# A change to a kernel

A Trainium2 kernel in raw Bass. Each change is traced through the code before it is run; then its result is given, and at the end why.

## The inputs

From the reference program:

~~~python
D_MODEL = 1024
BATCH = 1
SEQ = 256
DEPTH = 2
MEM_LEN = 256
EPS = 1e-6
N_BRANCH = 4
BRANCH_W = 256
CONV_W = 3
GLA_HEADS = 4
GLA_DK = 64
GLA_DV = 64
GLA_RANK = 16
GLA_TAU = 16.0
GLA_CHUNK = 64
S5_GROUP = 16
S5_GROUPS = BRANCH_W // S5_GROUP
S5_STATE = 64
S5_DT_MIN = 1e-3
S5_DT_MAX = 1e-1
DSA_HEADS = 4
DSA_HEAD_DIM = 64
IDX_HEADS = 8
IDX_DIM = 32
DSA_TOPK = 256
Q_BLOCK = 128
ROPE_THETA = 500000.0
ROPE_FRAC = 4
X_HEADS = 4
X_HEAD_DIM = 128
N_GROUPS = 4
EXPERTS_PER_GROUP = 4
N_EXPERTS = N_GROUPS * EXPERTS_PER_GROUP
TOPK_IN_GROUP = 2
D_FF_EXPERT = 512
IN_SPLITS = (
    BRANCH_W, BRANCH_W, BRANCH_W,
    GLA_HEADS * GLA_DK, GLA_HEADS * GLA_DK, GLA_HEADS * GLA_DV,
    GLA_HEADS * GLA_DV, GLA_RANK,
    BRANCH_W,
    DSA_HEADS * DSA_HEAD_DIM, DSA_HEAD_DIM, DSA_HEAD_DIM,
    IDX_HEADS * IDX_DIM, IDX_DIM, IDX_HEADS,
    N_BRANCH * D_MODEL,
)
D_IN = sum(IN_SPLITS)
kernel_name = 'hybrid_gated_conv_gla_s5_dsa_hmoe'
~~~

The reference program's inputs, by name, type and shape:

~~~text
x: float32 [1, 256, 1024]
mem: float32 [1, 256, 1024]
positions: int32 [1, 256]
norm_mix: float32 [2, 1024]
w_in: float32 [2, 1024, 6840]
conv_w: float32 [2, 3, 256]
conv_b: float32 [2, 256]
gla_a_up: float32 [2, 16, 256]
gla_a_b: float32 [2, 256]
gla_norm: float32 [2, 256]
s5_lambda_re: float32 [2, 16, 64]
s5_lambda_im: float32 [2, 16, 64]
s5_log_dt: float32 [2, 16]
s5_b_re: float32 [2, 16, 64, 16]
s5_b_im: float32 [2, 16, 64, 16]
s5_c_re: float32 [2, 16, 16, 64]
s5_c_im: float32 [2, 16, 16, 64]
s5_d: float32 [2, 256]
s5_w_glu: float32 [2, 256, 256]
s5_b_glu: float32 [2, 256]
w_branch: float32 [2, 4, 256, 1024]
w_out: float32 [2, 1024, 1024]
norm_cross: float32 [2, 1024]
w_cq: float32 [2, 1024, 512]
w_ckv: float32 [2, 1024, 1024]
w_co: float32 [2, 512, 1024]
norm_ffn: float32 [2, 1024]
w_route_group: float32 [2, 1024, 4]
b_route_group: float32 [2, 4]
w_route_expert: float32 [2, 1024, 16]
b_route_expert: float32 [2, 16]
w_e_gate: float32 [2, 16, 1024, 512]
w_e_up: float32 [2, 16, 1024, 512]
w_e_down: float32 [2, 16, 512, 1024]
norm_mem: float32 [1024]
norm_final: float32 [1024]
~~~

## The kernel

This version passes the check below. Parts that the changes do not touch are left out, as marked.

~~~python
from contextlib import ExitStack
import numpy as np
import concourse.bass as bass
from concourse import mybir
# ... lines 5 to 10 stand in the diff
D = 1024
S = 256
TB = S // P
KD = D // P
L = 2
EPS = 1e-6
W = 256
PI = float(np.pi)
# ... lines 19 to 21 left out
NS = 3
SLOT = KD * 512
N_EXP = 16
# ... lines 25 to 28 left out
         "g4", "g5", "g6", "g7", "br23", "wo0", "wo1", "cq", "co"]
MIX_COLS = {"m5": (D_K, GATES), "m3": (S_U, D_K), "m1": (C_C, G_K), "m2": (G_K, G_R),
            "m4": (G_R, S_U), "m0": (C_H, C_C)}
# ... lines 32 to 38 stand in the diff
    params=1, sp_in=1, sp_out=1, sp2_in=1, sp2_out=1, bt_mm=1, ct_mm=1, bc_ev=2, b2_ready=1,
    u_mm=1, st_ready=1, dl_mm=3, dl_ev=3, mx=2, ex=2, p_ready=1, pt_mm=3, pt_ev=3,
    o_mm=2, o_sq=2, o_ms=1, o_rt=1, o_done=1, sr=1, od_mm=1, od_ev=1, ybt_mm=1, ybt_ev=1,
    e_in=1, e_tab=1, bu_mm=8, bu_ev=8, zin=8, z_out=8, xs=8, yk=8, s5y=1, gelu=1, glu_mm=1, glu_ev=1, yc=1,
# ... lines 43 to 50 stand in the diff
    with ExitStack() as ctx:
        def sb(name, shape, dt=F32):
            return ctx.enter_context(nc.sbuf_tensor(name, shape, dt))
        sems = {}
        def sem(name):
            if name not in sems:
                sems[name] = ctx.enter_context(nc.semaphore(name))
            return sems[name]
        bank = [ctx.enter_context(nc.psum_tensor(f"bank{i}", [P, 512], F32)) for i in range(8)]
        ring = sb("ring", [P, NS, SLOT])
        x = sb("x", [P, TB, D])
# ... lines 62 to 74 stand in the diff
        mc_j = sb("mc_j", [P, 1], I32)
        pos_i = sb("pos_i", [P, TB], I32)
        pos_f = sb("pos_f", [P, TB])
# ... lines 78 to 83 left out
        g_fm = sb("g_fm", [P, 4, KD])
# ... lines 85 to 91 left out
        s5_c = sb("s5_c", [P, 2, 2, 64])
        s5_d = sb("s5_d", [P, 2])
        b_glu = sb("b_glu", [P, 2])
# ... lines 95 to 100 stand in the diff
        ki4 = sb("ki4", [P, TB, 4, 32])
        rp = sb("rp", [P, 4, TB, 32])
        qTd = sb("qTd", [P, 2, S])
# ... lines 104 to 112 left out
        pT = sb("pT", [P, 3, 4, P])
# ... lines 114 to 136 left out
        E = sb("E", [P, 2, 8, S])
# ... lines 138 to 148 left out
        Ef = E[:].rearrange("p r t s -> p (r t s)")
        qTx = Ef[:, 0:1024].rearrange("p (h s) -> p h s", h=4)
        oTx = Ef[:, 1024:2048].rearrange("p (h s) -> p h s", h=4)
# ... lines 152 to 165 stand in the diff
                self.e, self.name, self.n, self.l, self.base = eng, name, 0, None, 0
                self.own = sem(name + "_steps")
            def link(self, ins):
                ins.then_inc(self.own, 1)
                self.n += 1
                self.e.wait_ge(self.own, self.base + self.n)
                if self.name in ("pool", "pe"):
                    self.settle()
            def enter(self, l, stride):
                self.l, self.before, self.stride = l, self.n, stride
                self.base, self.n = l * stride + self.n, 0
            def leave(self):
                assert self.n < self.stride, (self.name, self.n)
                self.e.sem_inc(self.own, self.stride - self.n)
                self.base, self.n, self.l = L * self.stride + self.before, 0, None
            def done(self, ins, name, times=1):
                ins.then_inc(sem(name), 1)
                produced[name] = produced.get(name, 0) + times
            def need(self, name, k):
                per = PER[name]
                l = self.l if self.l is not None else L
# ... lines 187 to 206 stand in the diff
                return ap.rearrange("o (p k) n -> p (o k) n", p=P)
            one = bass.ds(l, 1)
            if name in MIX_COLS:
                a, b = MIX_COLS[name]
                return k_tiles(w_in[one, :, a:b]), KD, b - a
            if name[0] == "g":
                a = GATES + int(name[1:]) * 512
                return k_tiles(w_in[one, :, a:a + 512]), KD, 512
            if name.startswith("ckv"):
                a = int(name[3]) * 512
                return k_tiles(T["w_ckv"][one, :, a:a + 512]), KD, 512
            if name.startswith("br"):
                i = int(name[2])
                return T["w_branch"][one, i:i + 2].rearrange("o i (j p) n -> p (o i j) n", p=P), 4, D
            if name.startswith("wo"):
                a = int(name[2]) * 512
                return k_tiles(T["w_out"][one, :, a:a + 512]), KD, 512
            if name == "cq":
                return k_tiles(T["w_cq"][one]), KD, 512
            if name == "co":
                return T["w_co"][one].rearrange("o (h p) n -> p (o h) n", p=P), 4, D
        def slot(s, k, n):
            return ring[:, s, 0:k * n].rearrange("p (k n) -> p k n", n=n)
        block = ctx.enter_context(nc.Block())
        @block.sync
        def _(sp_):
            q = Order(sp_, "sp")
            sp_.dma_start(x[:], T["x"].rearrange("o (t p) n -> p (o t) n", p=P)).then_inc(sem("x_loaded"), 16)
# ... lines 235 to 249 stand in the diff
        @block.tensor
        def _(pe):
            q = Order(pe, "pe")
            mm = nc.tensor.matmul
            tr = nc.tensor.transpose
            def chunk(i):
                s = slot_of[i]
                pe.wait_ge(ld[s], q.l * (16 * loads[s]) + 16 * nth[i])
                return s
            def tokens_major(dst, src, w, nk):
                for k in range(nk):
                    ins = mm(dst, src(k), w(k), start=(k == 0), stop=(k == nk - 1))
                return ins
            def transposes(need_h):
                for t in range(TB):
# ... lines 265 to 267 left out
                    for j in range(4):
                        for k in (2 * j, 2 * j + 1):
                            for tb in range(TB):
# ... lines 271 to 277 stand in the diff
            for j in range(4):
                for k in (2 * j, 2 * j + 1):
                    for tb in range(TB):
                        ins = tr(bank[4 + j][:, (k % 2) * S + tb * P:(k % 2) * S + tb * P + P],
                                 h[:, tb, k::KD], ident[:])
                ins.then_inc(sem("m_tp_mm"), 1)
            pe.wait_ge(sem("m_tp_v"), 4)
            with pe.Fori(0, L) as l:
# ... lines 286 to 289 left out
                def feature_major(dst, s, n, c0, m=P, src=hT):
                    w = slot(s, KD, n)
                    for k in range(KD):
                        ins = mm(dst, w[:, k, c0:c0 + m], src[:, k, :], start=(k == 0), stop=(k == KD - 1))
# ... lines 294 to 302 left out
                pe.sem_inc(sem("used"), 1) if False else None
                mark = []
                def used(ins):
                    pass
                q.need("mix_mm", 2)
                q.done(pe, "used") if False else pe.sem_inc(sem("used"), 1)
# ... lines 309 to 316 left out
                pe.sem_inc(sem("used"), 1)
# ... lines 318 to 323 left out
                pe.sem_inc(sem("used"), 1)
# ... lines 325 to 332 left out
                pe.sem_inc(sem("used"), 1)
# ... lines 334 to 341 left out
                pe.sem_inc(sem("used"), 1)
# ... lines 343 to 349 left out
                pe.sem_inc(sem("used"), 1)
                def gates(g):
# ... lines 352 to 362 left out
                    pe.sem_inc(sem("used"), 1)
# ... lines 364 to 476 left out
                for u, b in ((0, 6), (1, 7), (2, 4)):
                    if b == 4:
                        q.need("o_done", 1)
                    for hd in range(4):
                        src = dl[:, 0, hd * P:hd * P + P] if u == 0 else \
# ... lines 482 to 496 left out
                def cross_keys():
# ... lines 498 to 504 left out
                    pe.sem_inc(sem("used"), 1)
                def cross_values():
# ... lines 507 to 511 left out
                    pe.sem_inc(sem("used"), 1)
# ... lines 513 to 546 left out
                def merge(i):
                    src = (yaT, ybT, ycT, ydT)[i]
# ... lines 549 to 563 left out
                    if i % 2:
                        q.need("mg_mm", i * 4 + 4)
                        pe.sem_inc(sem("used"), 1)
# ... lines 567 to 581 left out
                for nh in range(2):
# ... lines 583 to 591 left out
                    pe.sem_inc(sem("used"), 1)
# ... lines 593 to 601 left out
                pe.sem_inc(sem("used"), 1)
# ... lines 603 to 626 left out
                w = slot(s, 4, D)
                for tb in range(TB):
                    for nh in range(2):
                        for hd in range(4):
                            ins = mm(bank[tb * 2 + nh][:], oTx[:, hd, tb * P:tb * P + P],
                                     w[:, hd, nh * 512:nh * 512 + 512], start=(hd == 0), stop=(hd == 3))
                        q.done(ins, "cy_mm")
                q.need("cy_mm", 4)
                pe.sem_inc(sem("used"), 1)
# ... lines 636 to 638 left out
                for tb in range(TB):
                    for k in range(KD):
                        ins = mm(bank[0][:, tb * 20:tb * 20 + 20], hT[:, k, tb * P:tb * P + P], w_rt[:, k, :],
                                 start=(k == 0), stop=(k == KD - 1))
# ... lines 643 to 677 stand in the diff
            q = Order(act, "act")
            A = nc.scalar.activation
            def copy(dst, src, **kw):
                return A(dst, src, ACT.Copy, **kw)
            act.wait_ge(sem("mem_loaded"), 16)
            for tb in range(TB):
                A(kTx[:].rearrange("p a b -> p (a b)"), h[:, tb, :], ACT.Square,
# ... lines 685 to 687 left out
            A(st[:, 2, :], st[:, 1, :], ACT.Sqrt).then_inc(sem("m_root"), 1)
            act.wait_ge(sem("ang_ready"), 1)
            A(rope_cs[:, 1].rearrange("p t f -> p (t f)"), rr[:, 0, :], ACT.Sin).then_inc(sem("rope_ready"), 1)
            A(rope_cs[:, 0].rearrange("p t f -> p (t f)"), rr[:, 1, :], ACT.Sin).then_inc(sem("rope_ready"), 1)
# ... lines 692 to 708 left out
            with act.Fori(0, L) as l:
# ... lines 710 to 807 left out
                for b in range(2):
                    q.need("cq_mm", b + 1)
                    q.done(copy(qTx[:, 2 * b:2 * b + 2, :].rearrange("p a b -> p (a b)"), bank[b][:]), "cq_ev")
                q.need("cmx", 1)
                for tb in range(TB):
                    for hd in range(4):
                        ins = A(px[:, tb, hd, :], bank[4 + 2 * tb + hd // 2][:, (hd % 2) * S:(hd % 2) * S + S], ACT.Exp,
                                bias=cst[:, 0, tb, hd:hd + 1], scale=128 ** -0.5, accum_out=cst[:, 1, tb, hd:hd + 1])
                q.done(ins, "cex")
                for n in (1, 3):
                    q.need("cpt_mm", n + 1)
                    q.done(copy(pTx[:, n // 2, 2:4, :].rearrange("p a b -> p (a b)"), bank[n][:]), "cpt_a")
                for hp in range(2):
                    q.need("co_mm", hp + 1)
                    q.done(copy(oTx[:, 2 * hp:2 * hp + 2, :].rearrange("p a b -> p (a b)"), bank[4 + hp][:]), "co_ev")
                q.need("cy_ev", 4)
                norm_stats(2)
                norm_evacuate(3, 2)
# ... lines 826 to 837 stand in the diff
            act.wait_ge(sem("f_meansq"), 1)
            A(st[:, 2, :], st[:, 1, :], ACT.Sqrt).then_inc(sem("f_root"), 1)
        @block.gpsimd
        def _(pool):
            q = Order(pool, "pool")
            g = nc.gpsimd
            def load(dst, src, name):
                pool.dma_start(dst, src, allow_slow_non_contiguous=True).then_inc(sem(name), 16)
            load(h[:], T["mem"].rearrange("o (t p) n -> p (o t) n", p=P), "mem_loaded")
            load(pos_i[:], T["positions"].rearrange("o (t p) -> p (o t)", p=P), "pos_loaded")
            load(g_fm[:, 3, :], T["norm_mem"].rearrange("(p k) -> p k", p=P), "gm_loaded")
            q.link(g.memset(ident[:], 0.0))
# ... lines 850 to 855 stand in the diff
                                   base=-64, pattern=[[0, 64]], channel_multiplier=1))
            q.link(g.memset(cneg[:], 0.0))
            q.link(g.affine_select(out=cneg[:], in_=cneg[:], compare_op=ALU.is_ge, fill=NEG, base=0,
                                   pattern=[[-1, P]], channel_multiplier=1))
# ... lines 860 to 864 left out
            q.link(g.memset(mask_b[64:128, 1:2], 1.0))
            g.memset(junk[:], 0.0)
# ... lines 867 to 873 stand in the diff
                def par(dst, src):
                    load(dst, src, "par_loaded")
                par(g_fm[:, 0, :], fm(T["norm_mix"]))
                for i, n in enumerate(("s5_lambda_re", "s5_lambda_im")):
                    par(lam[:, i, :], T[n][one].rearrange("o (t g) s -> (g s) (o t)", g=2))
                for g2 in range(2):
                    par(lam[64 * g2:64 * g2 + 64, 2, :],
                        T["s5_log_dt"][one].rearrange("o (t g) -> g (o t)", g=2)[g2:g2 + 1].broadcast_to([64, 8]))
                for i, n in enumerate(("s5_b_re", "s5_b_im")):
                    par(s5_b[:, i], T[n][one].rearrange("o (t g) s c -> (g s) (o t) c", g=2))
                for i, n in enumerate(("s5_c_re", "s5_c_im")):
                    par(s5_c[:, i], T[n][one].rearrange("o (a g) c s -> (g c) (o a) s", a=2))
                par(g_fm[:, 1, :], fm(T["norm_cross"]))
                par(g_fm[:, 2, :], fm(T["norm_ffn"]))
                par(conv_w[:], T["conv_w"][one].rearrange("o k (j p) -> p (o k) j", p=P))
                par(conv_b[:], jp(T["conv_b"]))
# ... lines 890 to 939 left out
                for t in range(8):
# ... lines 941 to 943 left out
                    g.tensor_tensor(gel[:], zo, bc(E[:, 0:1, t, :], [P, 2, S]), ALU.mult)
                    q.link(g.tensor_tensor(ycT[:], zo, bc(E[:, 1:2, t, :], [P, 2, S]), ALU.mult))
                    q.link(g.tensor_tensor(xb[:, t % 2, 0, :], gel[:, 0, :], ycT[:, 1, :], ALU.subtract))
                    q.done(g.tensor_tensor(xb[:, t % 2, 1, :], gel[:, 1, :], ycT[:, 0, :], ALU.add), "xs")
                    q.need("xs", t + 1)
                for n in range(16):
                    i, tb, nh = n // 4, (n // 2) % 2, n % 2
                    q.need("mg_ev", n + 1)
                    src = gs[:, tb, i % 2, nh * 512:nh * 512 + 512]
                    dst_ = h[:, tb, nh * 512:nh * 512 + 512]
                    if i == 0:
                        q.done(g.tensor_copy(dst_, src), "mg_add")
# ... lines 956 to 963 stand in the diff
            q = Order(dve, "dve")
            v = nc.vector
# ... lines 966 to 974 stand in the diff
            for i in range(8):
                v.memset(invf[:, i:i + 1], float(inv[i]))
            dve.wait_ge(sem("pos_loaded"), 16)
            link(v.tensor_copy(pos_f[:], pos_i[:]))
            link(v.tensor_tensor(ang[:], bc(pos_f[:].unsqueeze(2), [P, TB, 8]),
                                 bc(invf[:].unsqueeze(1), [P, TB, 8]), ALU.mult))
            def reduce_angle(a, r_sin, r_cos, t0, t1):
                magic = 1.5 * 2.0 ** 23
                c1 = 6.28125
                c2 = float(np.float32(2 * np.pi - c1)) if False else 0.0019350051879882812
                c3 = float(2 * np.pi - c1 - c2)
                link(v.tensor_scalar(t0, a, 1.0 / (2 * PI), magic, ALU.mult, ALU.add))
                link(v.tensor_scalar(t0, t0, magic, None, ALU.subtract))
# ... lines 988 to 994 left out
            dve.sem_inc(sem("ang_ready"), 1)
# ... lines 996 to 1004 left out
            for j in range(4):
                dve.wait_ge(sem("m_tp_mm"), j + 1)
                v.tensor_tensor(memT[:, 2 * j:2 * j + 2, :], bank[4 + j][:].rearrange("p (k s) -> p k s", k=2),
                                bc(g_fm[:, 3, 2 * j:2 * j + 2].unsqueeze(2), [P, 2, S]), ALU.mult).then_inc(sem("m_tp_v"), 1)
# ... lines 1009 to 1038 left out
            with dve.Fori(0, L) as l:
# ... lines 1040 to 1042 left out
                s_ = lambda i: sp[:, i, :]
# ... lines 1044 to 1052 left out
                dve.sem_inc(sem("h_free"), 1)
# ... lines 1054 to 1096 left out
                dve.sem_inc(sem("ls_in"), 1)
# ... lines 1098 to 1106 left out
                for n in range(8):
# ... lines 1108 to 1111 left out
                    for i in range(2):
                        hd = n % 4 + 4 * i
                        src = rl[:, n % 2, i * wide:i * wide + wide]
# ... lines 1115 to 1195 left out
                for t in range(8):
# ... lines 1197 to 1200 left out
                    dve.sem_inc(sem("bu_ev"), 1)
# ... lines 1202 to 1216 left out
                for n in range(16):
                    i, tb, nh = n // 4, (n // 2) % 2, n % 2
# ... lines 1219 to 1225 left out
                for n in range(4):
                    nh, tb = n // 2, n % 2
                    q.need("wo_mm", n + 1)
                    xv = x[:, tb, nh * 512:nh * 512 + 512]
# ... lines 1230 to 1242 left out
                for n in (0, 2):
                    q.need("cpt_mm", n + 1)
                    ins = v.tensor_copy(pTx[:, n // 2, 0:2, :].rearrange("p a b -> p (a b)"), bank[n][:])
                    if n == 0:
                        ins.then_inc(sem("cpt_v"), 1)
                    else:
                        ins.then_inc(sem("cpt_v"), 1)
                q.need("cpt_v", 2)
                q.need("cpt_a", 2)
                dve.sem_inc(sem("cpt_ev"), 4)
                for n in range(4):
                    tb, nh = n // 2, n % 2
                    q.need("cy_mm", n + 1)
                    xv = x[:, tb, nh * 512:nh * 512 + 512]
                    q.done(v.tensor_tensor(xv, xv, bank[n][:], ALU.add), "cy_ev")
# ... lines 1258 to 1260 left out
                r_ = lambda i: rx[:, i]
                link(v.tensor_tensor(rt[:], bank[0][:, 0:40].rearrange("p (t n) -> p t n", t=2),
                                     bc(b_rt[:].unsqueeze(1), [P, TB, 20]), ALU.add))
                dve.sem_inc(sem("rt_e1"), 1)
# ... lines 1265 to 1274 left out
                for tb in range(TB):
                    link(v.tensor_tensor(rxx[:, tb], rt[:, tb, 4:20].rearrange("p (g e) -> p g e", g=4),
                                         bc(r_(5)[:, tb, :].unsqueeze(2), [P, 4, 4]), ALU.mult))
                link(v.tensor_tensor(rxx[:, :, 0:2, :], rxx[:, :, 0:2, :], rxx[:, :, 2:4, :], ALU.add))
                link(v.tensor_tensor(r_(8), rxx[:, :, 0, :], rxx[:, :, 1, :], ALU.add))
                first_max(r_(8), r_(0), r_(3), r_(4), r_(9))
                link(v.tensor_tensor(r_(6), r_(8), bc(r_(0)[:, :, 0:1], [P, TB, 4]), ALU.subtract))
                dve.sem_inc(sem("rt_x1"), 1)
                link(v.scalar_tensor_tensor(out=r_(8), in0=r_(9), scalar=NEG, in1=r_(8), op0=ALU.mult, op1=ALU.add))
                first_max(r_(8), r_(0), r_(3), r_(4), r_(10))
                q.need("rt_x2", 1)
                link(v.tensor_tensor(r_(9), r_(9), r_(10), ALU.add))
                link(v.tensor_tensor(r_(7), r_(7), r_(9), ALU.mult))
                link(v.tensor_reduce(r_(0)[:, :, 0], r_(7), AX, ALU.add))
                link(v.tensor_reduce(r_(0)[:, :, 1], r_(2), AX, ALU.add))
                link(v.tensor_tensor(r_(0)[:, :, 2], r_(0)[:, :, 0], r_(0)[:, :, 1], ALU.mult))
                link(v.reciprocal(r_(0)[:, :, 3], r_(0)[:, :, 2]))
                link(v.tensor_tensor(r_(7), r_(7), bc(r_(0)[:, :, 3:4], [P, TB, 4]), ALU.mult))
# ... lines 1293 to 1315 stand in the diff
            dve.wait_ge(sem("f_root"), 1)
            link(v.reciprocal(st[:, 3, :], st[:, 2, :]))
            dve.wait_ge(sem("go_loaded"), 16)
            for tb in range(TB):
                v.scalar_tensor_tensor(out=h[:, tb, :], in0=x[:, tb, :], scalar=st[:, 3, tb:tb + 1], in1=g_out,
                                       op0=ALU.mult, op1=ALU.mult).then_inc(sem("out_ready"), 1)
        for name, n in produced.items():
# ... lines 1323 to 1329 stand in the diff
        's5_w_glu', 's5_b_glu', 'w_branch', 'w_out', 'norm_cross', 'w_cq', 'w_ckv', 'w_co', 'norm_ffn',
        'w_route_group', 'b_route_group', 'w_route_expert', 'b_route_expert', 'w_e_gate', 'w_e_up',
        'w_e_down', 'norm_mem', 'norm_final']
def kernel(**inputs):
# ... lines 1334 to 1336 left out
    arrays, T = {}, {}
    for name in _INS:
        a = np.ascontiguousarray(inputs[name])
        arrays["in_" + name] = a
        T[name] = nc.dram_tensor("in_" + name, a.shape, mybir.dt.from_np(a.dtype), kind="ExternalInput").ap()
    out = nc.dram_tensor("out", (1, S, D), F32, kind="ExternalOutput").ap()
    trunk(nc, T, out)
    r = _run(nc, [arrays], core_ids=[0])
    return r.results[0]["out"]
~~~

## The check

Each version is built for the chip and then run in the instruction-level simulator with its race detector on. The run must end, and the outputs must be finite and agree with the reference within bounds. A version can fail by a data race, a semaphore race, a deadlock, NaN or inf, wrong values, a read of memory that it has not written, or a refusal by the build. The simulator fills memory that was never written with NaN and refuses most reads of bytes that still belong to an earlier tile.

## Change 1, to the kernel above

~~~diff
--- before.py
+++ after.py
@@ -5,6 +5,7 @@
 ALU = mybir.AluOpType
 ACT = mybir.ActivationFunctionType
 F32 = mybir.dt.float32
+F32R = mybir.dt.float32r
 I32 = mybir.dt.int32
 AX = mybir.AxisListType.X
 P = 128
@@ -32,7 +33,7 @@
 ND = len(DENSE)
 NCH = ND + 3 * N_EXP
 PER = dict(
-    used=NCH,
+    used=ND,
     sumsq=6, meansq=3, root=3, h_ready=6, tp_mm=16, tp_v=8, tp_a=8, hg_ready=2,
     mix_mm=12, mix_ev=12, rope=1, sa_mm=3, sa_ev=3, la_mm=1, la_ev=1, ix_mm=8, ix_ev=8, ix_acc=8,
     ls_in=1, ls_ab=1, ls_ex=1, gla_cum=1, gla_exp=1, gla_qk=1, ketok_mm=1, ketok_ev=1, att_mm=2, att_ev=2,
@@ -43,8 +44,14 @@
     u_conv=1, gate_mm=16, gate_ev=16, ckv_mm=4, ckv_ev=4, mg_mm=16, mg_ev=16, mg_add=16,
     wo_mm=4, wo_ev=4, cq_mm=2, cq_ev=2, cl_mm=4, cmx=1, cex=1, cp=1, cpt_mm=4, cpt_ev=4,
     co_mm=2, co_ev=2, cy_mm=4, cy_ev=4, rt_mm=1, rt_e1=1, rt_x1=1, comb=1,
-    gu_mm=64, gu_sg=64, gu_ev=64, dn_mm=64, dn_ev=64, layer_done=1, par_ld=0,
+    hs=1, flag=1, ffn_done=1,
 )
+PER_TURN = dict(split=3, w_hi=12, w_lo=12, w_used=12, pick=1, pickT_mm=1, pickT=1, ga_mm=2, ga_hi=2, ga_lo=2,
+                act_gate=1, hid=1, hidT_mm=1, hidT_hi=1, hidT_lo=1, y_mm=2, y_hi=2, y_lo=2,
+                sc_mm=4, x_acc=4)
+PASSES = 2
+RP = 6
+PIECE = SLOT // 4
 def bc(ap, shape):
     return ap.broadcast_to(shape)
 def trunk(nc, T, out):
@@ -62,13 +69,14 @@
         h = sb("h", [P, TB, D])
         hT = sb("hT", [P, KD, S])
         memT = sb("memT", [P, KD, S])
-        gs = sb("gs", [P, TB, 2, D])
-        kTx = sb("kTx", [P, 4, S])
-        vx = sb("vx", [P, TB, 512])
         ident = sb("ident", [P, P])
         gla_mask = sb("gla_mask", [P, P])
         cneg = sb("cneg", [P, P])
         scan_keep = sb("scan_keep", [P, S])
+        tri = sb("tri", [P, P])
+        ones = sb("ones", [P, P])
+        slot_no = sb("slot_no", [P, P])
+        flag = sb("flag", [P, 1], I32)
         mask_b = sb("mask_b", [P, 2])
         mask_c = sb("mask_c", [P, 2])
         mc_i = sb("mc_i", [P, 1], I32)
@@ -95,6 +103,12 @@
         w_glu = sb("w_glu", [P, 2, W])
         b_rt = sb("b_rt", [P, 20])
         w_rt = sb("w_rt", [P, KD, 20])
+        outer, branch_ctx = ctx, ExitStack()
+        def sb(name, shape, dt=F32):
+            return branch_ctx.enter_context(nc.sbuf_tensor(name, shape, dt))
+        gs = sb("gs", [P, TB, 2, D])
+        kTx = sb("kTx", [P, 4, S])
+        vx = sb("vx", [P, TB, 512])
         dt_ = sb("dtok", [P, TB, 424])
         dq = sb("dq", [P, TB, W])
         kk = sb("kk", [P, TB, 2, 64])
@@ -152,14 +166,32 @@
         px = Ef[:, 2048:4096].rearrange("p (t h m) -> p t h m", t=TB, h=4)
         pTx = gs[:].rearrange("p a b c -> p (a b c)")[:, 0:2048].rearrange("p (b h s) -> p b h s", b=2, h=4)
         cst = sb("cst", [P, 3, TB, 4])
-        sg = Ef[:, 0:1024].rearrange("p (t s) -> p t s", t=4)
-        heT = Ef[:, 1024:2048].rearrange("p (t s) -> p t s", t=4)
-        pf = pT[:].rearrange("p a b c -> p (a b c)")
-        rt = pf[:, 0:40].rearrange("p (t n) -> p t n", t=TB)
-        rx = pf[:, 40:136].rearrange("p (i t n) -> p i t n", i=12, t=TB)
-        rxx = pf[:, 136:168].rearrange("p (t g e) -> p t g e", t=TB, g=4)
-        comb = pf[:, 168:200].rearrange("p (t g e) -> p t g e", t=TB, g=4)
-        g_out = gs[:].rearrange("p a b c -> p (a b c)")[:, 0:D]
+        branch_ctx.close()
+        def sb(name, shape, dt=F32):
+            return outer.enter_context(nc.sbuf_tensor(name, shape, dt))
+        g_bc = sb("g_bc", [P, D])
+        hs_hi = sb("hs_hi", [P, TB, D], F32R)
+        hs_lo = sb("hs_lo", [P, TB, D], F32R)
+        ga_hi = sb("ga_hi", [P, KD, P], F32R)
+        ga_lo = sb("ga_lo", [P, KD, P], F32R)
+        pick = sb("pick", [P, TB, P], F32R)
+        pickT = sb("pickT", [P, S], F32R)
+        act_g = sb("act_g", [P, 512])
+        hid = sb("hid", [P, 512])
+        hidT_hi = sb("hidT_hi", [P, 4, P], F32R)
+        hidT_lo = sb("hidT_lo", [P, 4, P], F32R)
+        y_hi = sb("y_hi", [P, D], F32R)
+        y_lo = sb("y_lo", [P, D], F32R)
+        w_hi = sb("w_hi", [P, RP, PIECE], F32R)
+        w_lo = sb("w_lo", [P, RP, PIECE], F32R)
+        rt = sb("rt", [P, TB, 20])
+        rx = sb("rx", [P, 12, TB, 4])
+        rxx = sb("rxx", [P, TB, 4, 4])
+        comb = sb("comb", [P, TB, 4, 4])
+        sel = sb("sel", [P, TB, 4, 4])
+        place = sb("place", [P, TB, PASSES, N_EXP])
+        most = sb("most", [P, 2])
+        g_out = g_bc[:]
         produced = {}
         class Order:
             def __init__(self, eng, name):
@@ -187,20 +219,34 @@
                 self.e.wait_ge(sem(name), l * per + k)
                 if self.name == "pool" or self.name == "sp":
                     self.settle()
+            def need_turn(self, name, p, e, k):
+                per = PER_TURN[name]
+                self.e.wait_ge(sem(name), (self.l * PASSES + p) * (N_EXP * per) + e * per + k)
+            def turns(self, p, one):
+                one(p, 0, first=True)
+                self.settle()
+                with self.e.Fori(1, N_EXP - 1) as e:
+                    one(p, e)
+                one(p, N_EXP - 1, last=True)
+            def passes(self, one_pass, signals):
+                one_pass(0)
+                self.e.wait_ge(sem("flag"), self.l + 1)
+                self.settle()
+                more = self.e.value_load(flag[0:1, 0:1], min_val=0, max_val=1)
+                with self.e.If(more):
+                    one_pass(1)
+                with self.e.Else():
+                    for name, n in signals:
+                        self.e.sem_inc(sem(name), n)
             def settle(self):
                 self.e.sem_inc(sem("settled"), 1)
+        SC_BANKS = (7, 0, 1, 4)
         ld = [sem(f"loaded{s}") for s in range(NS)]
         slot_of = [i % NS for i in range(NCH)]
         e_slot = slot_of[ND:ND + 3]
-        loads = [slot_of.count(s) for s in range(NS)]
-        nth = [slot_of[:i].count(slot_of[i]) + 1 for i in range(NCH)]
-        last_in = {}
-        before = []
-        for i in range(2 * NCH):
-            s = slot_of[i % NCH]
-            if i >= NCH:
-                before.append(last_in[s] - NCH)
-            last_in[s] = i
+        dense_loads = [slot_of[:ND].count(s) for s in range(NS)]
+        loads = [n + PASSES * N_EXP for n in dense_loads]
+        nth = [slot_of[:i].count(slot_of[i]) + 1 for i in range(ND)]
         w_in = T["w_in"]
         def chunk_src(name, l):
             def k_tiles(ap):
@@ -235,15 +281,23 @@
             with sp_.Fori(0, L) as l:
                 q.l = l
                 for i, name in enumerate(DENSE):
-                    q.need("used", before[i] + 1 + NS)
+                    if i < NS:
+                        sp_.wait_ge(sem("split"), l * (PASSES * N_EXP * 3) + NS)
+                        q.settle()
+                    else:
+                        q.need("used", i - NS + 1)
                     src, k, n = chunk_src(name, l)
                     sp_.dma_start(slot(slot_of[i], k, n), src).then_inc(ld[slot_of[i]], 16)
-                with sp_.Fori(0, N_EXP) as e:
-                    for j, (wt, kk_, nn) in enumerate((("w_e_gate", KD, 512), ("w_e_up", KD, 512), ("w_e_down", 4, D))):
-                        sp_.wait_ge(sem("used"), l * NCH + e * 3 + (ND + j - NS + 1 + NS))
-                        q.settle()
-                        src = T[wt][bass.ds(l, 1), bass.ds(e, 1)].rearrange("o i (p k) n -> p (o i k) n", p=P)
-                        sp_.dma_start(slot(e_slot[j], kk_, nn), src).then_inc(ld[e_slot[j]], 16)
+                def experts(p):
+                    with sp_.Fori(0, N_EXP) as e:
+                        for j, (wt, k, n) in enumerate((("w_e_gate", KD, 512), ("w_e_up", KD, 512), ("w_e_down", 4, D))):
+                            if p == 0:
+                                q.need("used", ND + j - NS + 1)
+                            q.need_turn("split", p, e, j + 1)
+                            q.settle()
+                            src = T[wt][bass.ds(l, 1), bass.ds(e, 1)].rearrange("o i (p k) n -> p (o i k) n", p=P)
+                            sp_.dma_start(slot(e_slot[j], k, n), src).then_inc(ld[e_slot[j]], 16)
+                q.passes(experts, [(f"loaded{s}", 16 * N_EXP) for s in range(NS)])
             sp_.wait_ge(sem("out_ready"), 2)
             sp_.dma_start(out.rearrange("o (t p) n -> p (o t) n", p=P), h[:]).then_inc(sem("stored"), 16)
             sp_.wait_ge(sem("stored"), 16)
@@ -271,7 +325,6 @@
                                 ins = tr(bank[4 + j][:, (k % 2) * S + tb * P:(k % 2) * S + tb * P + P],
                                          h[:, tb, k::KD], ident[:])
                         q.done(ins, "tp_mm")
-            pe.sem_inc(sem("used"), NS)
             pe.wait_ge(sem("ident_ready"), 1)
             for tb in range(TB):
                 pe.wait_ge(sem("m_h_ready"), tb + 1)
@@ -643,35 +696,86 @@
                 q.done(ins, "rt_mm")
                 q.need("rt_e1", 1)
                 q.settle()
-                with pe.Fori(0, N_EXP) as e:
+                q.need("hs", 1)
+                sel_ = lambda tb: sel[:, tb].rearrange("p g e -> p (g e)")
+                mm(bank[0][:, 0:16], tri[:], sel_(0), start=True, stop=True)
+                mm(bank[0][:, 16:32], tri[:], sel_(1), start=True, stop=False)
+                mm(bank[0][:, 16:32], ones[:], sel_(0), start=False, stop=True)
+                mm(bank[0][:, 32:48], ones[:], sel_(0), start=True, stop=False)
+                q.done(mm(bank[0][:, 32:48], ones[:], sel_(1), start=False, stop=True), "rank_mm")
+                def split_products(dst, a_hi, a_lo, b_hi, b_lo, first, last):
+                    mm(dst, a_hi, b_hi, start=first, stop=False)
+                    mm(dst, a_hi, b_lo, start=False, stop=False)
+                    return mm(dst, a_lo, b_hi, start=False, stop=last)
+                def gather(p, e, banks_free):
+                    q.need_turn("pick", p, e, 1)
+                    if banks_free:
+                        q.need_turn("x_acc", p, e - 1, 0)
+                    for b in range(2):
+                        for k in range(4 * b, 4 * b + 4):
+                            for tb in range(TB):
+                                mm(bank[b][:, (k % 4) * P:(k % 4) * P + P], hs_hi[:, tb, k::KD], pick[:, tb, :],
+                                   start=(tb == 0), stop=False)
+                                ins = mm(bank[b][:, (k % 4) * P:(k % 4) * P + P], hs_lo[:, tb, k::KD], pick[:, tb, :],
+                                         start=False, stop=(tb == 1))
+                        ins.then_inc(sem("ga_mm"), 1)
+                def turn(p, e, first=False, last=False):
                     for j in range(2):
-                        pe.wait_ge(ld[e_slot[j]], l * (16 * loads[e_slot[j]]) + e * 16 + 16 * nth[ND + j])
-                        w = slot(e_slot[j], KD, 512)
-                        for ft in range(4):
-                            if j == 0:
-                                pe.wait_ge(sem("gu_ev"), l * 64 + e * 4 + ft + 1)
-                            for k in range(KD):
-                                ins = mm(bank[ft][:, j * S:j * S + S], w[:, k, ft::4], hT[:, k, :],
-                                         start=(k == 0), stop=(k == KD - 1))
-                            if j == 1:
-                                ins.then_inc(sem("gu_mm"), 1)
                         if j == 0:
-                            ins.then_inc(sem("used"), 1)
-                    pe.wait_ge(sem("gu_mm"), l * 64 + e * 4 + 4)
-                    pe.sem_inc(sem("used"), 1)
-                    pe.wait_ge(ld[e_slot[2]], l * (16 * loads[e_slot[2]]) + e * 16 + 16 * nth[ND + 2])
-                    w = slot(e_slot[2], 4, D)
-                    pe.wait_ge(sem("he_ready"), l * 64 + e * 4 + 4)
-                    for tb in range(TB):
+                            q.need_turn("ga_lo", p, e, 2)
+                        for i in range(4):
+                            n = 4 * j + i
+                            q.need_turn("w_lo", p, e, n + 1)
+                            for k in (2 * i, 2 * i + 1):
+                                c = slice((k % 2) * 512, (k % 2) * 512 + 512)
+                                ins = split_products(bank[2 + j][:], ga_hi[:, k, :], ga_lo[:, k, :], w_hi[:, n % RP, c],
+                                                     w_lo[:, n % RP, c], k == 0, k == KD - 1)
+                            ins.then_inc(sem("w_used"), 1)
+                        if j == 0:
+                            for tb in range(TB):
+                                ins = tr(bank[5][:, tb * P:tb * P + P], pick[:, tb, :].bitcast(F32), ident[:])
+                            ins.then_inc(sem("pickT_mm"), 1)
+                    if not last:
+                        gather(p, e + 1, not first)
+                    elif not first:
+                        q.need_turn("x_acc", p, e, 0)
+                    q.need_turn("hid", p, e, 1)
+                    for t in range(4):
+                        ins = tr(bank[4][:, t * P:t * P + P], hid[:, t::4], ident[:])
+                    ins.then_inc(sem("hidT_mm"), 1)
+                    q.need_turn("hidT_lo", p, e, 1)
+                    q.need_turn("pickT", p, e, 1)
+                    for t in range(4):
+                        n = 8 + t
+                        q.need_turn("w_lo", p, e, n + 1)
                         for nh in range(2):
-                            b = tb * 2 + nh
-                            pe.wait_ge(sem("dn_ev"), l * 64 + e * 4 + b + 1)
-                            for ft in range(4):
-                                ins = mm(bank[4 + b][:], heT[:, ft, tb * P:tb * P + P], w[:, ft, nh * 512:nh * 512 + 512],
-                                         start=(ft == 0), stop=(ft == 3))
-                            ins.then_inc(sem("dn_mm"), 1)
-                    pe.wait_ge(sem("dn_mm"), l * 64 + e * 4 + 4)
-                    pe.sem_inc(sem("used"), 1)
+                            c = slice(nh * 512, nh * 512 + 512)
+                            ins = split_products(bank[5 + nh][:], hidT_hi[:, t, :], hidT_lo[:, t, :], w_hi[:, n % RP, c],
+                                                 w_lo[:, n % RP, c], t == 0, t == 3)
+                            if t == 3 and nh == 0:
+                                ins.then_inc(sem("y_mm"), 1)
+                        if t < 3:
+                            ins.then_inc(sem("w_used"), 1)
+                    ins.then_inc(sem("y_mm"), 1)
+                    pe.wait_ge(sem("y_mm"), (l * PASSES + p) * (2 * N_EXP) + e * 2 + 2)
+                    pe.sem_inc(sem("w_used"), 1)
+                    for nh in range(2):
+                        c = slice(nh * 512, nh * 512 + 512)
+                        q.need_turn("y_lo", p, e, nh + 1)
+                        if nh == 0 and not last:
+                            q.need_turn("ga_lo", p, e + 1, 2)
+                        for tb in range(TB):
+                            b = SC_BANKS[nh * 2 + tb]
+                            mm(bank[b][:], pickT[:, tb * P:tb * P + P], y_hi[:, c], start=True, stop=False)
+                            mm(bank[b][:], pickT[:, tb * P:tb * P + P], y_lo[:, c], start=False,
+                               stop=True).then_inc(sem("sc_mm"), 1)
+                def one_pass(p):
+                    if p == 1:
+                        pe.wait_ge(sem("x_acc"), (l * PASSES + 1) * (4 * N_EXP))
+                    gather(p, 0, False)
+                    q.turns(p, turn)
+                q.passes(one_pass, [(n, N_EXP * PER_TURN[n]) for n in
+                                    ("ga_mm", "pickT_mm", "hidT_mm", "y_mm", "w_used", "sc_mm")])
                 q.leave()
         @block.scalar
         def _(act):
@@ -826,12 +930,45 @@
                 q.need("rt_x1", 1)
                 A(rx[:, 2].rearrange("p a b -> p (a b)"), rx[:, 1].rearrange("p a b -> p (a b)"), ACT.Exp)
                 q.done(A(rx[:, 7].rearrange("p a b -> p (a b)"), rx[:, 6].rearrange("p a b -> p (a b)"), ACT.Exp), "rt_x2")
-                with act.Fori(0, N_EXP) as e:
-                    for ft in range(4):
-                        act.wait_ge(sem("gu_mm"), l * 64 + e * 4 + ft + 1)
-                        act.wait_ge(sem("gu_ev"), l * 64 + e * 4 + ft + 1)
-                        A(sg[:, ft, :], bank[ft][:, 0:S], ACT.Silu).then_inc(sem("gu_sg"), 1)
-                act.wait_ge(sem("dn_ev"), l * 64 + 64 + 4)
+                q.need("hs_f", 2)
+                for tb in range(TB):
+                    q.done(copy(hs_hi[:, tb, :], h[:, tb, :]), "hs_h")
+                def pieces(p, e, js):
+                    for j in js:
+                        s_ = e_slot[j]
+                        act.wait_ge(ld[s_], l * (16 * loads[s_]) + 16 * (dense_loads[s_] + p * N_EXP + 1) + e * 16)
+                        for i in range(4):
+                            n = 4 * j + i
+                            q.need_turn("w_used", p, e, n + 1)
+                            copy(w_hi[:, n % RP, :], ring[:, s_, i * PIECE:i * PIECE + PIECE]).then_inc(sem("w_hi"), 1)
+                def gathered(p, e):
+                    for b in range(2):
+                        q.need_turn("ga_mm", p, e, b + 1)
+                        copy(ga_hi[:, 4 * b:4 * b + 4, :].rearrange("p a b -> p (a b)"),
+                             bank[b][:]).then_inc(sem("ga_hi"), 1)
+                def turn(p, e, first=False, last=False):
+                    pieces(p, e, (1,))
+                    q.need_turn("pickT_mm", p, e, 1)
+                    copy(pickT[:, :], bank[5][:, 0:S]).then_inc(sem("pickT"), 1)
+                    pieces(p, e, (2,))
+                    act.wait_ge(sem("w_used"), (l * PASSES + p) * (12 * N_EXP) + e * 12 + 8 + RP)
+                    A(act_g[:, :], bank[2][:], ACT.Silu).then_inc(sem("act_gate"), 1)
+                    if not last:
+                        gathered(p, e + 1)
+                    q.need_turn("hidT_mm", p, e, 1)
+                    copy(hidT_hi[:].rearrange("p a b -> p (a b)"), bank[4][:]).then_inc(sem("hidT_hi"), 1)
+                    if not last:
+                        pieces(p, e + 1, (0,))
+                    for nh in range(2):
+                        q.need_turn("y_mm", p, e, nh + 1)
+                        copy(y_hi[:, nh * 512:nh * 512 + 512], bank[5 + nh][:]).then_inc(sem("y_hi"), 1)
+                def one_pass(p):
+                    gathered(p, 0)
+                    pieces(p, 0, (0,))
+                    q.turns(p, turn)
+                q.passes(one_pass, [(n, N_EXP * PER_TURN[n]) for n in
+                                    ("w_hi", "ga_hi", "pickT", "act_gate", "hidT_hi", "y_hi")])
+                act.wait_ge(sem("x_acc"), l * (PASSES * N_EXP * 4) + PASSES * N_EXP * 4)
                 q.leave()
             for tb in range(TB):
                 A(h[:, tb, :], x[:, tb, :], ACT.Square, accum_out=st[:, 0, tb:tb + 1]).then_inc(sem("f_sumsq"), 1)
@@ -850,6 +987,11 @@
             g.affine_select(out=ident[:], in_=ident[:], compare_op=ALU.not_equal, fill=1.0, base=0,
                             pattern=[[-1, P]], channel_multiplier=1).then_inc(sem("ident_ready"), 1)
             q.link(g.memset(gla_mask[:], 1.0))
+            q.link(g.memset(ones[:], 1.0))
+            q.link(g.affine_select(out=tri[:], in_=ones[:], compare_op=ALU.is_ge, fill=0.0, base=0,
+                                   pattern=[[1, P]], channel_multiplier=-1))
+            q.link(g.iota(slot_no[:], pattern=[[1, P]], base=0, channel_multiplier=0,
+                          allow_small_or_imprecise_dtypes=True))
             q.link(g.affine_select(out=gla_mask[:], in_=gla_mask[:], compare_op=ALU.is_ge, fill=0.0, base=0,
                                    pattern=[[1, P]], channel_multiplier=-1))
             q.link(g.affine_select(out=gla_mask[:, 64:128], in_=gla_mask[:, 64:128], compare_op=ALU.is_ge, fill=0.0,
@@ -867,7 +1009,7 @@
             g.iota(mc_i[:], pattern=[[0, 1]], base=0, channel_multiplier=1).then_inc(sem("masks_ready"), 1)
             with pool.Fori(0, L) as l:
                 q.enter(l, 256)
-                pool.wait_ge(sem("layer_done"), l + 1)
+                q.need("ffn_done", 1)
                 one = bass.ds(l, 1)
                 fm = lambda t: t[one].rearrange("o (p k) -> p (o k)", p=P)
                 jp = lambda t: t[one].rearrange("o (j p) -> p (o j)", p=P)
@@ -956,8 +1098,10 @@
                     else:
                         q.need("mg_add", n - 3)
                         q.done(g.tensor_tensor(dst_, dst_, src, ALU.add), "mg_add")
+                q.need("cy_ev", 4)
+                load(g_bc[:], T["norm_ffn"][one].broadcast_to([P, D]), "g_loaded")
                 q.leave()
-            pool.wait_ge(sem("dn_ev"), 4 + 64 * L)
+            pool.wait_ge(sem("ffn_done"), L + 1)
             load(g_out, T["norm_final"].rearrange("(o n) -> o n", o=1).broadcast_to([P, D]), "go_loaded")
         @block.vector
         def _(dve):
@@ -966,9 +1110,9 @@
             flat = lambda t: t[:].rearrange("p a b -> p (a b)")
             flat3 = lambda t: t[:].rearrange("p a b c -> p (a b c)")
             link = q.link
-            dve.sem_inc(sem("layer_done"), 1)
-            dve.sem_inc(sem("gu_ev"), 4)
-            dve.sem_inc(sem("dn_ev"), 4)
+            dve.sem_inc(sem("ffn_done"), 1)
+            dve.sem_inc(sem("split"), NS)
+            dve.sem_inc(sem("w_used"), RP)
             dve.wait_ge(sem("m_sumsq"), 2)
             v.tensor_scalar(st[:, 1, :], st[:, 0, :], 1.0 / D, EPS, ALU.mult, ALU.add).then_inc(sem("m_meansq"), 1)
             inv = (500000.0 ** (-np.arange(8) * 0.125)).astype(np.float32)
@@ -1293,23 +1437,87 @@
                 for tb in range(TB):
                     link(v.tensor_tensor(comb[:, tb], bc(r_(5)[:, tb, :].unsqueeze(2), [P, 4, 4]),
                                          bc(r_(7)[:, tb, :].unsqueeze(1), [P, 4, 4]), ALU.mult))
-                q.settle()
                 combf = comb[:].rearrange("p t g e -> p t (g e)")
-                with dve.Fori(0, N_EXP) as e:
-                    for ft in range(4):
-                        dve.wait_ge(sem("gu_sg"), l * 64 + e * 4 + ft + 1)
-                        v.tensor_tensor(heT[:, ft, :], sg[:, ft, :], bank[ft][:, S:2 * S],
-                                        ALU.mult).then_inc(sem("he_ready"), 1)
-                    dve.wait_ge(sem("he_ready"), l * 64 + e * 4 + 4)
-                    dve.sem_inc(sem("gu_ev"), 4)
-                    for b in range(4):
-                        tb, nh = b // 2, b % 2
-                        dve.wait_ge(sem("dn_mm"), l * 64 + e * 4 + b + 1)
+                for tb in range(TB):
+                    ins = v.tensor_tensor(sel[:, tb], bc(r_(5)[:, tb, :].unsqueeze(2), [P, 4, 4]),
+                                          bc(r_(9)[:, tb, :].unsqueeze(1), [P, 4, 4]), ALU.mult)
+                q.done(ins, "hs")
+                dve.wait_ge(sem("g_loaded"), l * 16 + 16)
+                for tb in range(TB):
+                    q.done(v.tensor_tensor(h[:, tb, :], h[:, tb, :], g_bc[:], ALU.mult), "hs_f")
+                q.need("rank_mm", 1)
+                self_ = sel[:].rearrange("p t g e -> p t (g e)")
+                link(v.tensor_reduce(most[:, 0:1], bank[0][:, 32:48], AX, ALU.max))
+                v.tensor_scalar(flag[:], most[:, 0:1], float(P), None, ALU.is_gt).then_inc(sem("flag"), 1)
+                link(v.tensor_tensor(place[:, :, 0, :], bank[0][:, 0:32].rearrange("p (t n) -> p t n", t=2), self_, ALU.mult))
+                link(v.tensor_scalar(place[:, :, 0, :], place[:, :, 0, :], 1.0, None, ALU.subtract))
+                link(v.tensor_scalar(place[:, :, 1, :], place[:, :, 0, :], float(P), None, ALU.subtract))
+                for tb in range(TB):
+                    q.need("hs_h", tb + 1)
+                    ins = v.tensor_tensor(hs_lo[:, tb, :], h[:, tb, :], hs_hi[:, tb, :].bitcast(F32), ALU.subtract)
+                link(ins)
+                def choose(p, e):
+                    for tb in range(TB):
+                        at = place[:, tb, p, bass.ds(e, 1)] if not isinstance(e, int) else place[:, tb, p, e:e + 1]
+                        ins = v.tensor_scalar(pick[:, tb, :], slot_no[:], at, None, ALU.is_equal)
+                    ins.then_inc(sem("pick"), 1)
+                def pieces(p, e, js):
+                    for j in js:
+                        for i in range(4):
+                            n = 4 * j + i
+                            q.need_turn("w_hi", p, e, n + 1)
+                            v.tensor_tensor(w_lo[:, n % RP, :], ring[:, e_slot[j], i * PIECE:i * PIECE + PIECE],
+                                            w_hi[:, n % RP, :].bitcast(F32), ALU.subtract).then_inc(sem("w_lo"), 1)
+                        q.need_turn("w_lo", p, e, 4 * j + 4)
+                        dve.sem_inc(sem("split"), 1)
+                def gathered(p, e):
+                    for b in range(2):
+                        q.need_turn("ga_hi", p, e, b + 1)
+                        v.tensor_tensor(ga_lo[:, 4 * b:4 * b + 4, :].rearrange("p a b -> p (a b)"), bank[b][:],
+                                        ga_hi[:, 4 * b:4 * b + 4, :].rearrange("p a b -> p (a b)").bitcast(F32),
+                                        ALU.subtract).then_inc(sem("ga_lo"), 1)
+                def accumulate(p, e):
+                    for n in range(4):
+                        nh, tb = n // 2, n % 2
+                        q.need_turn("sc_mm", p, e, n + 1)
                         xv = x[:, tb, nh * 512:nh * 512 + 512]
-                        v.scalar_tensor_tensor(out=xv, in0=bank[4 + b][:], scalar=combf[:, tb, bass.ds(e, 1)], in1=xv,
-                                               op0=ALU.mult, op1=ALU.add).then_inc(sem("dn_ev"), 1)
-                    dve.wait_ge(sem("dn_ev"), l * 64 + e * 4 + 8)
-                dve.sem_inc(sem("layer_done"), 1)
+                        w = combf[:, tb, bass.ds(e, 1)] if not isinstance(e, int) else combf[:, tb, e:e + 1]
+                        v.scalar_tensor_tensor(out=xv, in0=bank[SC_BANKS[n]][:], scalar=w, in1=xv,
+                                               op0=ALU.mult, op1=ALU.add).then_inc(sem("x_acc"), 1)
+                def turn(p, e, first=False, last=False):
+                    pieces(p, e, (1,))
+                    if not first:
+                        accumulate(p, e - 1)
+                    if not last:
+                        q.need_turn("pickT_mm", p, e, 1)
+                        choose(p, e + 1)
+                    pieces(p, e, (2,))
+                    q.need_turn("act_gate", p, e, 1)
+                    v.tensor_tensor(hid[:, :], act_g[:, :], bank[3][:], ALU.mult).then_inc(sem("hid"), 1)
+                    if not last:
+                        gathered(p, e + 1)
+                    q.need_turn("hidT_hi", p, e, 1)
+                    v.tensor_tensor(hidT_lo[:].rearrange("p a b -> p (a b)"), bank[4][:],
+                                    hidT_hi[:].rearrange("p a b -> p (a b)").bitcast(F32),
+                                    ALU.subtract).then_inc(sem("hidT_lo"), 1)
+                    if not last:
+                        pieces(p, e + 1, (0,))
+                    for nh in range(2):
+                        c = slice(nh * 512, nh * 512 + 512)
+                        q.need_turn("y_hi", p, e, nh + 1)
+                        v.tensor_tensor(y_lo[:, c], bank[5 + nh][:], y_hi[:, c].bitcast(F32),
+                                        ALU.subtract).then_inc(sem("y_lo"), 1)
+                    if last:
+                        accumulate(p, e)
+                def one_pass(p):
+                    choose(p, 0)
+                    gathered(p, 0)
+                    pieces(p, 0, (0,))
+                    q.turns(p, turn)
+                q.passes(one_pass, [(n, N_EXP * PER_TURN[n]) for n in
+                                    ("split", "w_lo", "pick", "ga_lo", "hid", "hidT_lo", "y_lo", "x_acc")])
+                dve.wait_ge(sem("x_acc"), l * (PASSES * N_EXP * 4) + PASSES * N_EXP * 4)
+                dve.sem_inc(sem("ffn_done"), 1)
                 q.leave()
             dve.wait_ge(sem("f_sumsq"), 2)
             v.tensor_scalar(st[:, 1, :], st[:, 0, :], 1.0 / D, EPS, ALU.mult, ALU.add).then_inc(sem("f_meansq"), 1)
@@ -1323,7 +1531,7 @@
             if name in PER and PER[name] != n and name not in ("used",):
                 print("semaphore", name, "produced", n, "said", PER[name])
 N_PAR = 23
-for _n, _k in dict(h_free=1, rt_x2=1, cpt_v=2, cpt_a=2, settled=0).items():
+for _n, _k in dict(rank_mm=1, hs_f=2, hs_h=2, h_free=1, rt_x2=1, cpt_v=2, cpt_a=2, settled=0).items():
     PER[_n] = _k
 _INS = ['x', 'mem', 'positions', 'norm_mix', 'w_in', 'conv_w', 'conv_b', 'gla_a_up', 'gla_a_b', 'gla_norm',
         's5_lambda_re', 's5_lambda_im', 's5_log_dt', 's5_b_re', 's5_b_im', 's5_c_re', 's5_c_im', 's5_d',
~~~

### Trace

1. The diff in order.
- `used` becomes ND per layer. `PER_TURN` gives counts per expert and pass, with PASSES=2, RP=6 and PIECE=1024.
- `gs`, `kTx`, `vx` and the branch buffers move into a stack closed before the new FFN buffers (`hs_hi/lo`, `ga_*`, `pick*`, `hid*`, `y_*`, `w_hi/lo`, routing tables) are allocated over them. `tri`, `ones`, `slot_no` and `flag` are lasting.
- `Order` gains `need_turn`, `turns` and `passes`, the last with a runtime `If(more)`/`Else`.
- sync: dense loads wait on `split` or `used`; expert loads wait on `split`; `loaded{s}` is topped up in `Else`.
- tensor: rank products in bank 0, gather in banks 0-1, gate/up in 2-3, hidT in 4, pickT in 5, y in 5-6, scatter in 7,0,1,4.
- scalar and vector: hi/lo splits, choose, accumulate. gpsimd: constants, the `g_bc` load, `ffn_done`.

2. Does reusing the branch buffers collide? `g_bc` is loaded after `q.need("cy_ev", 4)`, which follows the cross-attention products that read `pTx`, `px` and `oTx`. At layer end scalar and vector wait for `x_acc` at `PASSES * N_EXP * 4` = 128 per layer, and gpsimd needs `ffn_done`. The exact placement and total size rest on left-out allocations, so no sum can be formed.

3. Rank products. Bank 0 columns 0:16, 16:32 and 32:48 form three groups, one after another. The Trainium skill's PSUM page says a start clears bits, not data, over the bank; each group is closed before the next start, so no partial sum is lost. `sel` is produced under `hs`, and the router's read of bank 0 is closed by `rt_e1`. `place`, `most` and `hs_lo` are linked before `choose`. This closes.

4. Ring of split weights. Vector starts `w_used` at 6. Scalar needs `e*12+n+1`, so piece n=6 needs one use, which frees index 0. PE gives 8 uses in gate/up, three in down and one after `y_mm`: 12. The gate activation waits for `e*12+14`, all eight gate/up uses. Piece 0 of the next expert needs 13, so seven uses; piece 3 needs 16, so ten, reached at down t=1. That needs `hidT_lo`, which vector issues before its own `pieces(e+1,(0,))`. No cycle.

5. Banks over turns. e=0: `gather(p,0,False)`, then gather 1 without an `x_acc` wait; banks 0-1 were emptied by `ga_lo` 2, awaited in the j=0 branch. Middle e=7: `gather(8)` needs `x_acc` 28, accumulations through e=6; vector accumulates 6 before `choose(8)`. Scatter waits `ga_lo` of e+1 before reusing banks 0 and 1, and bank 4 is released by `hidT_lo`. Bank 5 is free for pickT after both `y_lo`. e=15 takes the `elif` with `x_acc` 60 before hidT. This closes.

6. `pick` is overwritten only after `pickT_mm`, whose transposes follow the gather on PE; the TensorE page says matmuls complete in program order. `bitcast(F32)` gives transposes and subtractions plain fp32 views. The float32r matmuls read tiles written in F32R by scalar or vector. No illegal memory appears; the Trainium skill does not say what a strided float32r stationary operand requires.

7. `split` and the ring slots. Vector seeds 3. Sync for e=0, j=0 needs 1; for e=15, j=2 it needs 48, which is 45 true splits, all of experts 0 to 14. That load therefore overwrites a slot already read. The next layer's first three dense loads need 99 = 96 + 3. Counts close when both passes are counted.

8. The skipped pass. `passes` runs `one_pass(0)`, waits for `flag` at l+1, loads the value, and in `Else` does `self.e.sem_inc(sem(name), n)`. `flag` is set before pass 0 starts, so its wait orders nothing at the end of pass 0. 256 tokens with two experts each average 32 per expert against the limit 128, so `Else` is the likely branch, though the data decide.

9. Sync in `Else`. The last lines of `experts(0)` are `sp_.dma_start(slot(e_slot[j], k, n), src).then_inc(ld[e_slot[j]], 16)` for e=15, j=0,1,2. No wait for those loads follows. Then `loaded{s}` gets `16 * N_EXP` = 256 at once. Question: can a reader of expert 15 be let through by it? Scalar waits for `l*(16*loads) + 16*(dense_loads + 1) + 15*16`, that is, dense plus 16 loads. Before expert 15's own load lands, the semaphore holds dense plus 15 loads, 16 short. Sync's 256 covers that.

10. Does anything hold sync until then? Its last `need_turn("split", 0, 15, 3)` needs expert 14's down split, nothing of expert 15's down weights. The load is 2 MiB; the DMA page says the 16 engines finish independently and only the full increment means the data landed. So `Else` may run with the load in flight, and the wait in `pieces(0, 15, (2,))` can be met by sync's increment instead of the DMA's. `copy(w_hi[...], ring[...])` then has no sure order after the DMA write. This does not close.

11. Same pattern on PE: after the last scatter `sc_mm` gets 64 in `Else`, while vector waits for 61..64 of expert 15. The PSUM page warns that a sequencer increment is not a completion signal for earlier matmuls. Older lines guard this, as in `q.need("cy_mm", 4)` before `pe.sem_inc(sem("used"), 1)`; here no such wait stands. Scalar's last `y_hi` has the same form. Vector's `x_acc` is different: its final readers wait for the full 128, so every increment counts and that one closes.

12. Weighing. Arithmetic, banks and the two-pass counts hold. The fault is the bulk top-up of semaphores whose true increments are still pending, plainest on `loaded{s}`: waits for the last expert can be met by either source. In simulated time the DMA may well land before scalar reads, so values could come out right; the race detector should still object to the ambiguous wait. The forecast is a semaphore race at the end of pass 0 in layer 0, with a data race on the ring or bank as the alternative name.

Verdict before the run: it fails with a semaphore race (chance of passing: 20 in 100).

### Result

The version failed with a semaphore race.

~~~text
SemaphoreRace: Activation (I-6232) waits for semaphore $101 loaded1 >= 368, which can be met by SP (I-269) (incremented it to 368) and also by SP (I-347) (incremented it to 624): on hardware the wait may pass after either.
~~~

## Trying a fix

Step 10 found this. Activation's wait for `loaded1` >= 368, expert 15's load, can be met by SP's I-269, which reaches 368, or by the later `Else` increment to 624. Every signal list shares the slip, so `passes` must await pass 0's full counts, seeds included.

~~~diff
--- before.py
+++ after.py
@@ -231,4 +231,11 @@
             def passes(self, one_pass, signals):
                 one_pass(0)
+                for name, n in signals:
+                    if name.startswith("loaded"):
+                        s = int(name[-1])
+                        self.e.wait_ge(sem(name), self.l * (16 * loads[s]) + (16 * dense_loads[s] + n))
+                    else:
+                        seed = {"split": NS, "w_used": RP}.get(name, 0)
+                        self.e.wait_ge(sem(name), (self.l * PASSES + 1) * n + seed)
                 self.e.wait_ge(sem("flag"), self.l + 1)
                 self.settle()
~~~

Each bulk increment now follows every increment that a pass 0 wait counts. `loaded1` is awaited at 368 in layer 0; `split` at 51 and `w_used` at 198 include their seeds. The waits stand before the branch and need nothing of pass 1, so no cycle arises. A seed set too high would deadlock. A fault that the early stop hid, in layer 1, the final norm or the numerics, is the larger risk. Chance of passing: 77 in 100.

The patched version passed the check.

The run confirms that the full waits close the reported race in the simulator; it was not run on a chip. The patch cures the fault. It also holds back the taken branch, so sync cannot issue pass 1's first loads while pass 0's last ones are in flight. The wait on `x_acc` adds order that step 11 showed unneeded. The try's words "Every signal list shares the slip" are too wide: sync's list has it, and so do tensor's through `sc_mm` and scalar's through `y_hi`, but vector's list does not. Each pass 0 wait on a name in vector's list has passed before vector's top-up, or the increments that it counts come before that top-up; the final waits on `x_acc` count the top-up too. The hunk was tested as a whole, so its need for each other name is not proven.

## Why change 1 failed

An increment that a wait for at least a count did not count is safe when it is ordered after the wait, or after the increments that the wait counted; this settled rule decides, and sync's top-up had neither order. Before the change no branch skipped a load: DMA completions alone raised `loaded{s}`. A chip could be harmed (not run): scalar could copy stale weights.

The trace in hindsight. Steps 8 to 10 decided it, and they hold; the result also confirms the `Else` branch that step 8 left to the data. Step 10 argued from the down load; the message names `loaded1`, and which of the three weights uses that slot rests on the partly left-out `DENSE`. Step 11's second fault, `sc_mm` topped up by 64 beside waits of 61 to 64, was not reported; the patched version holds that top-up until the true 64 have come. Steps 2 and 6 left space and the strided float32r operand open; the patched version, which keeps both, settles them for the check only.

To carry over. When a skipped runtime branch tops up semaphores in bulk, check for each wait on them that does not count the top-up: the top-up must be ordered after that wait, or after the increments that the wait counted.
